# Pacing the last adaLN gate's row products through the two down-projection passes, with scheduling edges to the projection matmuls

A Trainium2 kernel in Tile, reviewed for correctness before it was run.

## The reference

~~~python
import jax
import jax.numpy as jnp
from jax import lax
import numpy as np
D_MODEL = 2048
BATCH = 1
SEQ = 512
DEPTH = 1
D_MIX = D_MODEL
D_RWKV = D_MIX // 2
RWKV_HEAD = 64
RWKV_HEADS = D_RWKV // RWKV_HEAD
D_POOL = D_MIX - D_RWKV
POOL_WINDOWS = (2, 4, 8, 16)
N_POOL_GROUPS = len(POOL_WINDOWS)
POOL_GROUP = D_POOL // N_POOL_GROUPS
DECAY_LORA = max(32, int(round(1.8 * D_RWKV ** 0.5 / 32)) * 32)
AAA_LORA = max(32, int(round(1.8 * D_RWKV ** 0.5 / 32)) * 32)
GATE_LORA = max(32, int(round(0.6 * D_RWKV ** 0.8 / 32)) * 32)
RWKV_SPLITS = (D_RWKV, 2 * D_RWKV, 3 * D_RWKV, 3 * D_RWKV + DECAY_LORA, 3 * D_RWKV + DECAY_LORA + AAA_LORA)
N_RWKV_COLS = 3 * D_RWKV + DECAY_LORA + AAA_LORA + GATE_LORA
D_IN = N_RWKV_COLS + D_POOL
D_FF = ((8 * D_MODEL // 3 + 255) // 256) * 256
CONV_WIDTH = 3
N_MOD = 6
RMS_EPS = 1e-6
GN_EPS = 64e-5
L2_EPS = 1e-12
kernel_name = 'hymba_rwkv7_pool_convffn_adaln'
def _rmsnorm(x, g):
    xf = x.astype(jnp.float32)
    y = xf * lax.rsqrt(jnp.mean(xf * xf, axis=-1, keepdims=True) + RMS_EPS)
    return (y * g.astype(jnp.float32)).astype(x.dtype)
def _token_shift(z):
    return jnp.pad(z, ((0, 0), (1, 0), (0, 0)))[:, :-1]
def _wkv7_scan(r, w, k, v, a, b):
    B, T, H, N = r.shape
    def step(S, inp):
        r_t, w_t, k_t, v_t, a_t, b_t = inp
        sa = jnp.einsum('bhvk,bhk->bhv', S, a_t)
        S = S * w_t[:, :, None, :] + sa[..., None] * b_t[:, :, None, :] + v_t[..., None] * k_t[:, :, None, :]
        y = jnp.einsum('bhvk,bhk->bhv', S, r_t)
        return S, y
    xs = (jnp.moveaxis(r, 1, 0), jnp.moveaxis(w, 1, 0), jnp.moveaxis(k, 1, 0),
          jnp.moveaxis(v, 1, 0), jnp.moveaxis(a, 1, 0), jnp.moveaxis(b, 1, 0))
    S0 = jnp.zeros((B, H, N, N), jnp.float32)
    _, ys = lax.scan(step, S0, xs)
    return jnp.moveaxis(ys, 0, 1)
def _rwkv7_mixer(p, mu, w0, w2, a0, a2, g2, k_k, k_a, r_k, ln_w, ln_b):
    B, T, _ = p.shape
    f32 = jnp.float32
    p = p + mu * (_token_shift(p) - p)
    r, k, v, xw, xa, xg = jnp.split(p, list(RWKV_SPLITS), axis=-1)
    w = -jax.nn.softplus(-(w0 + jnp.tanh(xw) @ w2)) - 0.5
    a = jax.nn.sigmoid(a0 + xa @ a2)
    g = jax.nn.sigmoid(xg) @ g2
    def heads(z):
        return z.reshape(B, T, RWKV_HEADS, RWKV_HEAD)
    kk = heads(k * k_k).astype(f32)
    kk = kk / jnp.maximum(jnp.sqrt(jnp.sum(kk * kk, axis=-1, keepdims=True)), L2_EPS)
    k = k * (1.0 + (a - 1.0) * k_a)
    r_h, k_h, v_h, a_h = heads(r), heads(k), heads(v), heads(a)
    decay = jnp.exp(-jnp.exp(heads(w).astype(f32)))
    y = _wkv7_scan(r_h.astype(f32), decay, k_h.astype(f32), v_h.astype(f32),
                   -kk, kk * a_h.astype(f32))
    mean = jnp.mean(y, axis=-1, keepdims=True)
    var = jnp.mean(jnp.square(y - mean), axis=-1, keepdims=True)
    y = ((y - mean) * lax.rsqrt(var + GN_EPS)).reshape(B, T, D_RWKV)
    y = (y * ln_w.astype(f32) + ln_b.astype(f32)).astype(p.dtype)
    bonus = jnp.sum(r_h * k_h * r_k, axis=-1, keepdims=True) * v_h
    return (y + bonus.reshape(B, T, D_RWKV)) * g
def _pool_mixer(u, pool_w, pool_b, pool_scale):
    B, T, _ = u.shape
    uf = u.astype(jnp.float32).reshape(B, T, N_POOL_GROUPS, POOL_GROUP)
    cs = jnp.cumsum(uf, axis=1)
    pos = jnp.arange(1, T + 1, dtype=jnp.float32)
    outs = []
    for gi, win in enumerate(POOL_WINDOWS):
        c_g = cs[:, :, gi]
        lag = jnp.pad(c_g, ((0, 0), (win, 0), (0, 0)))[:, :T]
        mean = (c_g - lag) / jnp.minimum(pos, win)[None, :, None]
        outs.append(mean - uf[:, :, gi])
    z = jnp.stack(outs, axis=2).astype(u.dtype)
    z = jnp.einsum('btgc,gcd->btgd', z, pool_w) + pool_b
    return z.reshape(B, T, D_POOL) * pool_scale
def _conv_ffn(h, w_up, conv_w, conv_b, w_down):
    T = h.shape[1]
    u = h @ w_up
    up = jnp.pad(u, ((0, 0), (CONV_WIDTH - 1, 0), (0, 0)))
    y = conv_b
    for j in range(CONV_WIDTH):
        y = y + conv_w[j] * up[:, j:j + T]
    val, gate = jnp.split(y, 2, axis=-1)
    return (jax.nn.silu(gate) * val) @ w_down
def setup_inputs(seed: int = 0) -> dict:
    key = jax.random.key(seed)
    ks = jax.random.split(key, 27)
    L = DEPTH
    def nrm(k, shape, scale):
        return jax.random.normal(k, shape, jnp.float32) * scale
    ratio = jnp.arange(D_RWKV, dtype=jnp.float32) / (D_RWKV - 1)
    w0 = (-7.0 + 5.0 * ratio ** 0.85 + 0.5)[None, :] + nrm(ks[5], (L, D_RWKV), 0.1)
    return {
        'x': nrm(ks[0], (BATCH, SEQ, D_MODEL), 1.0),
        'c': nrm(ks[1], (BATCH, D_MODEL), 1.0),
        'w_ada': nrm(ks[2], (L, D_MODEL, N_MOD * D_MODEL), D_MODEL ** -0.5),
        'b_ada': nrm(ks[3], (L, N_MOD * D_MODEL), 0.01),
        'norm1_g': 1.0 + nrm(ks[4], (L, D_MODEL), 0.05),
        'w_in': nrm(ks[6], (L, D_MODEL, D_IN), D_MODEL ** -0.5),
        'mu_shift': jax.random.uniform(ks[7], (L, N_RWKV_COLS), jnp.float32),
        'w0': w0,
        'w2': nrm(ks[8], (L, DECAY_LORA, D_RWKV), 0.5 * DECAY_LORA ** -0.5),
        'a0': nrm(ks[9], (L, D_RWKV), 0.1),
        'a2': nrm(ks[10], (L, AAA_LORA, D_RWKV), AAA_LORA ** -0.5),
        'g2': nrm(ks[11], (L, GATE_LORA, D_RWKV), GATE_LORA ** -0.5),
        'k_k': 0.85 + nrm(ks[12], (L, D_RWKV), 0.05),
        'k_a': 1.0 + nrm(ks[13], (L, D_RWKV), 0.05),
        'r_k': nrm(ks[14], (L, RWKV_HEADS, RWKV_HEAD), 0.1),
        'ln_x_w': 1.0 + nrm(ks[15], (L, D_RWKV), 0.05),
        'ln_x_b': nrm(ks[16], (L, D_RWKV), 0.01),
        'pool_w': nrm(ks[17], (L, N_POOL_GROUPS, POOL_GROUP, POOL_GROUP), POOL_GROUP ** -0.5),
        'pool_b': nrm(ks[18], (L, N_POOL_GROUPS, POOL_GROUP), 0.01),
        'pool_scale': 1.0 + nrm(ks[19], (L, D_POOL), 0.05),
        'w_out': nrm(ks[20], (L, D_MIX, D_MODEL), D_MIX ** -0.5),
        'norm2_g': 1.0 + nrm(ks[21], (L, D_MODEL), 0.05),
        'w_up': nrm(ks[22], (L, D_MODEL, 2 * D_FF), D_MODEL ** -0.5),
        'conv_w': nrm(ks[23], (L, CONV_WIDTH, 2 * D_FF), CONV_WIDTH ** -0.5),
        'conv_b': nrm(ks[24], (L, 2 * D_FF), 0.01),
        'w_down': nrm(ks[25], (L, D_FF, D_MODEL), D_FF ** -0.5),
        'norm_f_g': 1.0 + nrm(ks[26], (D_MODEL,), 0.05),
    }
def reference(x, c, w_ada, b_ada, norm1_g, w_in, mu_shift, w0, w2, a0, a2, g2,
              k_k, k_a, r_k, ln_x_w, ln_x_b, pool_w, pool_b, pool_scale, w_out,
              norm2_g, w_up, conv_w, conv_b, w_down, norm_f_g):
    c_act = jax.nn.silu(c)
    for l in range(DEPTH):
        mod = c_act @ w_ada[l] + b_ada[l]
        sh1, sc1, gt1, sh2, sc2, gt2 = jnp.split(mod[:, None, :], N_MOD, axis=-1)
        h = _rmsnorm(x, norm1_g[l]) * (1.0 + sc1) + sh1
        p = h @ w_in[l]
        y_rwkv = _rwkv7_mixer(p[..., :N_RWKV_COLS], mu_shift[l], w0[l], w2[l], a0[l], a2[l],
                              g2[l], k_k[l], k_a[l], r_k[l], ln_x_w[l], ln_x_b[l])
        y_pool = _pool_mixer(p[..., N_RWKV_COLS:], pool_w[l], pool_b[l], pool_scale[l])
        mix = jnp.concatenate([y_rwkv, y_pool], axis=-1) @ w_out[l]
        x = x + gt1 * mix
        h = _rmsnorm(x, norm2_g[l]) * (1.0 + sc2) + sh2
        x = x + gt2 * _conv_ffn(h, w_up[l], conv_w[l], conv_b[l], w_down[l])
    return _rmsnorm(x, norm_f_g)
_drawn_inputs = setup_inputs
def setup_inputs(seed=0):
    import zlib
    import numpy as np
    out = dict(_drawn_inputs(seed))
    spreads = {}
    factors = {'b_ada': 3.512,
     'w2': 2.745,
     'a0': 5.366,
     'ln_x_w': 4.883,
     'ln_x_b': 46.041,
     'pool_b': 8.0,
     'pool_scale': 2.686,
     'conv_b': 8.0}
    for name, (base, spread) in spreads.items():
        noise = np.random.default_rng([zlib.crc32(name.encode()), seed]).standard_normal(out[name].shape)
        drawn = base * np.exp(spread * noise) if base else spread * noise
        out[name] = jnp.asarray(drawn.astype(out[name].dtype))
    for name, factor in factors.items():
        out[name] = (out[name] * factor).astype(out[name].dtype)
    return out
~~~

## The kernel before

This version passed the check below.

Parts that the change does not touch are left out, as marked.

~~~python
from contextlib import ExitStack
import numpy as np
import concourse.bass as bass
import concourse.tile as tile
from concourse import mybir
from concourse._compat import with_exitstack
F32 = mybir.dt.float32
F32R = mybir.dt.float32r
BF16 = mybir.dt.bfloat16
AF = mybir.ActivationFunctionType
ALU = mybir.AluOpType
PSUM = bass.MemoryType.PSUM
P = 128
T = 512
D = 2048
KT = D // P
NF = 44
NP = 8
NC = 4
C = 64
NK = T // C
NQ = 4
WC = 512
NW = 10
NB = 8
Q = float(np.exp(-0.5))
WINS = (2, 4, 8, 16)
NORD = 5
NSEV = 26
NPC = 4
DK = 4
COLS = {}
_n = 0
for _name, _w in (
    ("b_ada", 96), ("n1", 16), ("n2", 16), ("nf", 16), ("mu", 27), ("w0", 8), ("a0", 8),
    ("kk", 8), ("ka", 8), ("rk", 8), ("lnw", 8), ("lnb", 8), ("pb", 8), ("psc", 8),
    ("cw", 264), ("cb", 88),
):
    COLS[_name] = _n
    _n += _w
NCOL = _n
POOLS = (3, 1, 2, 0)
WIN_ORDER = ["T0", "T1", "T2", "r0", "k0", "v0", "r1", "k1", "v1"]
for _p in range(2, NP):
    WIN_ORDER += [f"r{_p}", f"k{_p}", f"v{_p}"]
POOL_ORDER = [f"u{2 * _g + _i}" for _g in POOLS for _i in range(2)]
MIX_ORDER = [0, 1, 2, 3] + [8 + 2 * _g + _i for _g in POOLS for _i in range(2)] + [4, 5, 6, 7]
NM = 14
@with_exitstack
def block_kernel(ctx, tc, a, out, stop=None, dbg=None):
    nc = tc.nc
    V, S, G, PE = nc.vector, nc.scalar, nc.gpsimd, nc.tensor
    cp = ctx.enter_context(tc.tile_pool(name="const", bufs=1))
    actp = ctx.enter_context(tc.tile_pool(name="act", bufs=1))
    wp = ctx.enter_context(tc.tile_pool(name="wts", bufs=2))
    vec = cp.tile([P, NCOL], F32, tag="vec", name="vec")
    nc.sync.dma_start(vec, a["vec"][:, :])
    cmat = cp.tile([P, 4, P], F32, tag="cmat", name="cmat")
    nc.sync.dma_start(cmat, a["cmat"][:, :, :])
    ident, bones, cent, ones = (cmat[:, i, :] for i in range(4))
    masks = cp.tile([P, 2, C], F32, tag="masks", name="masks")
    nc.sync.dma_start(masks, a["mask2"][:, :, :])
    mlev = cp.tile([P, 2, 64], F32, tag="mlev", name="mlev")
    nc.sync.dma_start(mlev, a["mlev"][:, :, :])
    scanm = cp.tile([P, 2 * NK, C + 1], BF16, tag="scanm", name="scanm")
    nc.gpsimd.memset(scanm, 1.0)
    nc.gpsimd.memset(scanm[:, :, 0:1], 0.0)
    prec = cp.tile([P, 16], F32, tag="prec", name="prec")
    nc.sync.dma_start(prec, a["prec"][:, :])
    def col(name, i):
        return vec[:, COLS[name] + i : COLS[name] + i + 1]
    def cols(name, lo, hi):
        return vec[:, COLS[name] + lo : COLS[name] + hi]
    eps = cp.tile([P, 3], F32, tag="eps", name="eps")
    nc.gpsimd.memset(eps[:, 0:1], 1e-6)
    nc.gpsimd.memset(eps[:, 1:2], 64e-5)
    nc.gpsimd.memset(eps[:, 2:3], 0.0)
    drv = cp.tile([P, 27 + 8 + 8], F32, tag="drv", name="drv")
    V.tensor_scalar(drv[:, 0:27], cols("mu", 0, 27), -1.0, 1.0, op0=ALU.mult, op1=ALU.add)
    V.tensor_scalar(drv[:, 27:35], cols("ka", 0, 8), -1.0, 1.0, op0=ALU.mult, op1=ALU.add)
    V.tensor_mul(drv[:, 35:43], cols("pb", 0, 8), cols("psc", 0, 8))
    mod = cp.tile([P, 96], F32, tag="mod", name="mod")
    gsc1 = cp.tile([P, KT], F32, tag="gsc1", name="gsc1")
    gsc2 = cp.tile([P, KT], F32, tag="gsc2", name="gsc2")
    b1p = cp.tile([P, KT], F32, tag="b1p", name="b1p")
    V.tensor_scalar_add(b1p, cols("b_ada", 16, 32), 1.0)
    mark = [None, None]
    def split_weights(src, eng=V):
        w = src.shape[-1]
        raw = wp.tile([P, WC], F32, tag="wraw", name="wraw", bufs=4)
        nc.sync.dma_start(raw[:, 0:w], src)
        hi = wp.tile([P, WC], F32R, tag="whi", name="whi", bufs=3)
        mark[0] = S.copy(hi[:, 0:w], raw[:, 0:w]).ins
        lo = wp.tile([P, WC], F32R, tag="wlo", name="wlo", bufs=3)
        mark[1] = eng.tensor_tensor(lo[:, 0:w], raw[:, 0:w], hi[:, 0:w].bitcast(F32), op=ALU.subtract).ins
        return hi, lo
    def mm3(ps, wh, wl, xh, xl, start, stop):
        PE.matmul(ps, wh, xh, start=start, stop=False)
        PE.matmul(ps, wh, xl, start=False, stop=False)
        return PE.matmul(ps, wl, xh, start=False, stop=stop)
    def project(ps, src, acts, start=True, stop=True, engs=(V,)):
        n = len(acts)
        for k0 in range(0, n, WC // P):
            nk = min(WC // P, n - k0)
            wh, wl = split_weights(src[:, k0 * P : (k0 + nk) * P], engs[k0 // 4 % len(engs)])
            for kk in range(nk):
                k = k0 + kk
                sl = slice(kk * P, (kk + 1) * P)
                last = mm3(ps, wh[:, sl], wl[:, sl], *acts[k], start=start and k == 0, stop=stop and k == n - 1)
        return last
    def slots(k, tag="a"):
        return (actp.tile([P, T], F32R, tag=f"{tag}h{k}", name=f"{tag}h{k}"),
                actp.tile([P, T], F32R, tag=f"{tag}l{k}", name=f"{tag}l{k}"))
    def split_act(k, src):
        hi, lo = slots(k)
        S.copy(hi, src)
        V.tensor_tensor(lo, src, hi[:, :].bitcast(F32), op=ALU.subtract)
        return hi, lo
    def modulate(hi, lo, tmp, x, rstd, scale, bias):
        V.scalar_tensor_tensor(tmp, x, scale, rstd, op0=ALU.mult, op1=ALU.mult)
        S.activation(hi, tmp, AF.Identity, bias=bias)
        V.scalar_tensor_tensor(lo, tmp, bias, hi.bitcast(F32), op0=ALU.add, op1=ALU.subtract)
    def rms_stats(ps, acts, start=True, stop=True):
        n = acts.shape[1] // P
        for i in range(n):
            PE.matmul(ps[:, i : i + 1], acts[:, i * P : (i + 1) * P], ones[:, 0:1], start=start, stop=stop)
    def rms_rows(pool, ps, n):
        r = pool.tile([P, NC], F32, tag="rstd", name="rstd", bufs=2)
        S.activation(r[:, 0:n], ps[:, 0:n], AF.Sqrt, bias=eps[:, 0:1], scale=1.0 / D)
        V.reciprocal(r[:, 0:n], r[:, 0:n])
        dg = pool.tile([P, n, P], F32, tag="rdiag", name="rdiag", bufs=1)
        for i in range(n):
            V.tensor_scalar_mul(dg[:, i, :], ident, r[:, i : i + 1])
        return dg
    def rms_bcast(psb, dg, n):
        PE.matmul(psb[:, 0 : n * P], ones, dg[:, 0:n, :], start=True, stop=True)
    cact = tc.dram_tile([1, D], F32, name="cact")
    mixd = [tc.dram_tile([P, T], F32, name=f"mixd{i}") for i in range(16)]
    first = {}
    p0ctx = ExitStack()
    p0 = p0ctx.enter_context(tc.tile_pool(name="p0", bufs=1))
    if True:
        cb = p0.tile([P, D], F32, tag="cb", name="cb")
        nc.sync.dma_start(cb, a["c"][0:1, :].partition_broadcast(P))
        S.activation(cb, cb, AF.Silu)
        nc.sync.dma_start(cact, cb[0:1, :])
        su = {}
        rstd = p0.tile([P, T], F32, tag="rs0", name="rs0")
        ps0ctx = ExitStack()
        ps0 = ps0ctx.enter_context(tc.tile_pool(name="ps0", bufs=1, space=PSUM))
        def pf_bank(i):
            return ps0.tile([P, T], F32, tag=f"pf{i}", name=f"pf{i}")
        def ada_row(j):
            wa = p0.tile([P, D], F32, tag="wa", name="wa", bufs=4)
            nc.sync.dma_start(wa, a["ada1"][j, :, :])
            jk = p0.tile([P, D], BF16, tag="jk", name="jk", bufs=1)
            V.scalar_tensor_tensor(jk, wa, 1.0, cb, op0=ALU.mult, op1=ALU.mult, accum_out=mod[:, j : j + 1])
        def feed(banks, src, k, hl):
            n = len(banks)
            for i0 in range(0, n, WC // P):
                m = min(WC // P, n - i0)
                wh, wl = split_weights(src[k, :, i0 * P : (i0 + m) * P])
                for ii in range(m):
                    sl = slice(ii * P, (ii + 1) * P)
                    mm3(banks[i0 + ii], wh[:, sl], wl[:, sl], *hl, start=k == 0, stop=k == KT - 1)
        pu = [pf_bank(i) for i in range(7)]
        xs, H1 = [], []
        acc = p0.tile([P, T], F32, tag="sacc", name="sacc")
        for k in range(KT):
            if k % 2 == 0:
                xt = p0.tile([P, 2, T], F32, tag=f"x{k // 2}", name=f"x{k // 2}")
                nc.sync.dma_start(xt, a["xT"][:, k : k + 2, :])
                xs += [xt[:, 0, :], xt[:, 1, :]]
            ada_row(16 + k)
            V.scalar_tensor_tensor(gsc1[:, k : k + 1], mod[:, 16 + k : 17 + k], b1p[:, k : k + 1],
                                   col("n1", k), op0=ALU.add, op1=ALU.mult)
            hi, lo = slots(k)
            S.activation(hi, xs[k], AF.Copy, scale=gsc1[:, k : k + 1])
            V.scalar_tensor_tensor(lo, xs[k], gsc1[:, k : k + 1], hi[:, :].bitcast(F32), op0=ALU.mult, op1=ALU.subtract)
            H1.append((hi, lo))
            feed(pu, a["winu"], k, H1[k])
            if k == 0:
                S.activation(acc, xs[k], AF.Square)
            else:
                sq = p0.tile([P, T], F32, tag="sq", name="sq", bufs=2)
# ... lines 186 to 192 left out
        S.copy(rstd, psb)
        pu.append(pf_bank(7))
        project(pu[7], a["winu7"], H1)
        for i in range(8):
            t = p0.tile([P, T], F32, tag="us", name="us", bufs=2)
# ... lines 198 to 202 left out
        H = []
        for k in range(KT):
            ada_row(k)
            V.tensor_add(mod[:, k : k + 1], mod[:, k : k + 1], col("b_ada", k))
            h = p0.tile([P, T], F32, tag="h", name="h", bufs=2)
            hi, lo = slots(k)
            modulate(hi[:, :], lo[:, :], h, xs[k], rstd, gsc1[:, k : k + 1], mod[:, k : k + 1])
            H.append((hi, lo))
            feed(pf, a["win0"], k, H[k])
        p0ctx.close()
        actx = ExitStack()
        ra = actx.enter_context(tc.tile_pool(name="ra", bufs=1, reuse_waits="tile"))
        if True:
            def shift(ps, m, dst):
                S.activation(dst, ps, AF.Copy, scale=drv[:, m : m + 1])
                V.scalar_tensor_tensor(dst[:, 1:T], ps[:, 0 : T - 1], col("mu", m), dst[:, 1:T],
                                       op0=ALU.mult, op1=ALU.add)
            WID = {"EM": 2 * (16 + T), "EP": 2 * (16 + T), "K": 2 * (16 + T)}
            def cell(tag, name):
                return ra.tile([P, WID.get(tag, 2 * T)], F32, tag=tag, name=name)
            def two(t):
                return t[:, 0 : 2 * T].rearrange("p (x t) -> p x t", x=2)
            xwa = ra.tile([P, T], F32, tag="xwa", name="xwa")
# ... lines 226 to 229 left out
            for i in range(2):
# ... lines 231 to 233 left out
                hi = ra.tile([P, T], F32R, tag=f"xgh{i}", name=f"xgh{i}")
                S.copy(hi, t)
                xgh.append(hi)
            xg1h, xg2 = xgh
            xg1l = ra.tile([P, T], F32R, tag="xg1l", name="xg1l")
            V.tensor_tensor(xg1l, xg[:, 0, :], xg1h[:, :].bitcast(F32), op=ALU.subtract)
            V.tensor_tensor(xg2[64:96, :], xg[64:96, 1, :], xg2[64:96, :].bitcast(F32), op=ALU.subtract)
            RKV = ("R", "K", "V")
# ... lines 242 to 245 left out
    def load_pw(gi):
        t = ra.tile([P, 2 * T], F32, tag="war", name="pw", bufs=2)
# ... lines 248 to 252 left out
    def pool(gi):
# ... lines 254 to 266 left out
        z = two(cell("INV", "z"))
        V.scalar_tensor_tensor(z, cur[:, :, 16:], 1.0 / win, upad[:, :, 16:], op0=ALU.mult, op1=ALU.subtract)
        V.tensor_mul(z[:, :, 0:win], cur[:, :, 16 : 16 + win], prec[:, None, 0:win].to_broadcast([P, 2, win]))
        dve = V.tensor_sub(z[:, :, 0:win], z[:, :, 0:win], upad[:, :, 16 : 16 + win])
        mx = two(cell("AL", "mxp"))
# ... lines 272 to 280 left out
    psa = psctx.enter_context(tc.tile_pool(name="psa", bufs=1, space=PSUM, reuse_waits="tile"))
    def mmtile():
        return psa.tile([P, T], F32, tag="mm", name="mm", bufs=2)
    def batch():
        return psa.tile([P, 2, T], F32, tag="bt", name="bt", bufs=2)
    def chain():
        return psa.tile([P, 2, T], F32, tag="ch", name="ch")
# ... lines 288 to 291 left out
    HS = (slice(0, 64), slice(64, 128))
    HEADS = [(x, h) for h in range(2) for x in range(2)]
    TURNS = [(x, h) for x in range(2) for h in range(2)]
# ... lines 295 to 298 left out
    sall = ra.tile([P, 2, NK, C], F32, tag="sall", name="sall")
    G.memset(sall, 0.0)
    cq = [None]
    modq = ra.tile([P, 2, 48], F32, tag="modq", name="modq")
    def ada_rest(n0, n1):
        for n in range(n0, n1):
            kq, j = divmod(n, 48)
            if j == 0:
                cq[0] = ra.tile([P, 2 * T], F32, tag="cq", name="cq")
                nc.sync.dma_start(cq[0], cact[0:1, kq * 2 * T : (kq + 1) * 2 * T].partition_broadcast(P))
            wa = ra.tile([P, 2 * T], F32, tag="war", name="war", bufs=2)
            nc.sync.dma_start(wa, a["ada2"][kq, j, :, :])
            V.scalar_tensor_tensor(wa, wa, 1.0, cq[0], op0=ALU.mult, op1=ALU.mult,
                                   accum_out=modq[:, kq, j : j + 1])
    def slab(t):
        return t[:, 0 : 2 * T].rearrange("p (x c t) -> p x c t", x=2, c=NK)
    def rows(t):
        return t[:, 0 : 2 * T].rearrange("p (s t) -> p s t", t=C)
    def lead(t):
# ... lines 318 to 324 left out
    def front(g, rkv):
        r, k, v = rkv
        lws = []
        for x in range(2):
            lw = ra.tile([P, P], F32, tag="lw", name="lw", bufs=2)
            nc.sync.dma_start(lw, a["lora"][2 * g + x, :, 0, :])
            lws.append(lw)
        def c2(name, x):
            return col(name, 2 * g + x)
# ... lines 334 to 344 left out
        for x in range(2):
            act = S.activation(two(al)[:, x, :], psal[:, x, :], AF.Sigmoid, bias=c2("a0", x))
        with tc.issue_after(act.ins):
            act = S.preload_act_table_set("natural_log_exp_and_others")
        n = 2 * NK * (C + 1)
        V.tensor_tensor_scan(sg[:, 0:n], scanm[:, :, :].rearrange("p c t -> p (c t)"), sg[:, 0:n], 0.0,
                             op0=ALU.mult, op1=ALU.add)
        cs = lead(sg)
        mid = ra.tile([P, 2 * NK, 1], F32, tag="mid", name="mid")
# ... lines 354 to 357 left out
        fdec = ra.tile([P, 2 * NK, 1], F32, tag="fdec", name="fdec", bufs=2)
        with tc.issue_after(act.ins):
            S.activation(ep[:, 0:n], sg[:, 0:n], AF.Exp, scale=-Q)
            S.activation(em[:, 0:n], sg[:, 0:n], AF.Exp, scale=Q)
# ... lines 362 to 367 left out
        V.tensor_scalar_max(flat(inv), wide(psn), 1e-24)
        with tc.issue_after(act.ins):
            S.activation(flat(inv), flat(inv), AF.Ln)
            S.activation(flat(inv), flat(inv), AF.Exp, scale=-0.5)
        for x in range(2):
            norm = V.scalar_tensor_tensor(two(inv)[:, x, :], two(k)[:, x, :], c2("kk", x), two(inv)[:, x, :],
                                          op0=ALU.mult, op1=ALU.mult)
        return (al, ep, em, inv, fdec), norm
    def rest(g, rkv, fr):
# ... lines 377 to 380 left out
        ar = ra.tile([P, 2 * NK, 2, C], F32, tag="ar", name="ar")
        arx = ar[:, :, :, :].rearrange("p (x c) w t -> p x c w t", x=2)
        V.scalar_tensor_tensor(ar[:, :, 0, :], rows(inv), -1.0, lead(ep)[:, :, 0:C], op0=ALU.mult, op1=ALU.mult)
        bt = inv
        V.tensor_mul(flat(bt), flat(inv), flat(al))
        V.tensor_mul(rows(bt), rows(bt), lead(em)[:, :, 1:])
        V.tensor_mul(ar[:, :, 1, :], rows(r), lead(ep)[:, :, 1:])
        def scores(src, t):
            out = ra.tile([P, 2, NK, 2, C], F32, tag=f"s{src}", name=f"s{src}")
            for hh in range(2):
# ... lines 391 to 395 left out
                V.tensor_tensor(out[:, :, 4 * hh : 4 * hh + 4, :, :].rearrange("p x c w t -> p x c (w t)"),
                                ps[:, :, :].rearrange("p x (c u) -> p x c u", c=4),
                                masks[:, :, :].rearrange("p w t -> p (w t)")[:, None, None, :].to_broadcast(
                                    [P, 2, 4, 2 * C]), op=ALU.mult)
            return out
        def by_token(tag, src, mat):
# ... lines 402 to 416 left out
        nl = ra.tile([P, 16, 16], F32, tag="nl", name="nl")
        nc.sync.dma_start(nl, dn[:, :, :, :, :].rearrange("s i j a t -> (s i j) a t"))
        X = cell("X", "X")
# ... lines 420 to 441 left out
        sk = ra.tile([P, 2, NK, 2, C], F32, tag="sk", name="sk")
# ... lines 443 to 457 left out
        xyl = ra.tile([P, 2, 16, 16], F32, tag="xyl", name="xyl")
        V.tensor_copy(xyl[:, 1, :, :], nl)
        V.memset(xyl[:, 1, :, :].rearrange("p a t -> p (a t)")[:, 0:256:17], 1.0)
        prod = ra.tile([P, 64], F32, tag="prod", name="prod")
# ... lines 462 to 482 left out
        Y = cell("Y", "Y")
# ... lines 484 to 506 left out
        Y = slab(Y)
# ... lines 508 to 518 left out
        for c in range(NK):
            if c:
                for x, h in TURNS:
                    PE.matmul(pc[ty(h), x, 0:C], arx[HS[h], x, c, 0, :], sall[HS[h], x, c, :], start=True, stop=True)
                R = ra.tile([P, 2, C], F32, tag="rc", name="rc", bufs=2)
                V.tensor_add(R, pc[:, :, 0:C], xv[:, :, c, :])
            else:
                R = xv[:, :, 0, :]
# ... lines 527 to 532 left out
            if c:
                sf = ra.tile([P, 2, C], F32, tag="sf", name="sf")
# ... lines 535 to 578 left out
        for x in range(2):
            lw = ra.tile([P, 2, P], F32, tag="lg", name="lg", bufs=2)
            nc.sync.dma_start(lw, a["lora"][2 * g + x, :, 1:3, :])
            gw = ra.tile([P, 3, P], F32R, tag="gw", name="gw")
# ... lines 583 to 596 left out
    def win_some(pairs, which):
        for p, i in [(p, i) for p in pairs for i in which]:
            ps = win_tile(3 + 3 * p + i)
            t = ra.tile([P, T], F32, tag="spill", name="spill", bufs=2)
# ... lines 601 to 615 left out
    UNDER = {0: POOLS[0:1], 1: POOLS[1:2], 2: POOLS[2:4]}
# ... lines 617 to 619 left out
    for g in range(NQ):
# ... lines 621 to 638 left out
        with hp():
            next(quad, None)
            if g < NQ - 1:
                rkv = [r, k] + load_cells(g + 1, (2,))
        if g < NQ - 1:
            ada_rest(24 * g, 24 * g + 24)
        if g == 2:
            V.tensor_add(mod[:, 32:48], modq[:, 0, 0:16], modq[:, 1, 0:16])
            V.tensor_add(mod[:, 32:48], mod[:, 32:48], cols("b_ada", 32, 48))
    M = []
    def load_mix(i):
        t = wp.tile([P, WC], F32, tag="wraw", name="mxl", bufs=4)
        nc.sync.dma_start(t, mixd[MIX_ORDER[i]])
        M.append(split_act(i, t))
    for i in range(NM):
        load_mix(i)
    part = []
    for f in range(NW):
# ... lines 657 to 660 left out
        project(ps, a["wout"][f, :, 0 : NM * P], M)
        V.scalar_tensor_tensor(xt[:, f % 2, :], ps, mod[:, 32 + f : 33 + f], xt[:, f % 2, :], op0=ALU.mult, op1=ALU.add)
        d = tc.dram_tile([P, T], F32, name=f"part{f}")
        nc.sync.dma_start(d, xt[:, f % 2, :])
        part.append(d)
    ada_rest(72, 96)
    V.tensor_add(mod[:, 48:80], modq[:, 0, 16:48], modq[:, 1, 16:48])
    V.tensor_add(mod[:, 48:80], mod[:, 48:80], cols("b_ada", 48, 80))
    V.scalar_tensor_tensor(gsc2, mod[:, 64:80], 1.0, cols("n2", 0, 16), op0=ALU.add, op1=ALU.mult)
    M += last_mix
    psctx.close()
# ... lines 672 to 674 left out
    rb = ctx.enter_context(tc.tile_pool(name="rb", bufs=1, reuse_waits="tile"))
    psm = ctx.enter_context(tc.tile_pool(name="psm", bufs=8, space=PSUM, reuse_waits="tile"))
    HT = T // 2
    H2 = [(rb.tile([P, T], F32R, tag=f"hh{k}", name=f"hh{k}"), rb.tile([P, T], F32R, tag=f"hl{k}", name=f"hl{k}"))
          for k in range(KT)]
    x2d = [tc.dram_tile([P, T], F32, name=f"x2d{f}") for f in range(KT)]
    actd = [tc.dram_tile([P, T], F32, name=f"actd{j}") for j in range(NF)]
    def stage(name):
        st = ExitStack()
        return st, st.enter_context(tc.tile_pool(name=name, bufs=1, reuse_waits="tile"))
    def bank():
        return psm.tile([P, T], F32, tag="b", name="b")
    def half(acts, hf):
        sl = slice(hf * HT, (hf + 1) * HT)
        return [(h[:, sl], l[:, sl]) for h, l in acts]
    def sumsq(acc, src, lo, hi, fresh):
        if fresh:
            S.activation(acc[:, lo:hi], src, AF.Square)
        else:
            t = rx.tile([P, T], F32, tag="h2", name="sqx", bufs=2)
            S.activation(t[:, lo:hi], src, AF.Square)
            V.tensor_add(acc[:, lo:hi], acc[:, lo:hi], t[:, lo:hi])
    def residual(f, ps, gate, acc, lo, hi, fresh):
        V.scalar_tensor_tensor(x2[f][:, lo:hi], ps, gate, x2[f][:, lo:hi], op0=ALU.mult, op1=ALU.add)
        sumsq(acc, x2[f][:, lo:hi], lo, hi, fresh)
    def norm_rows(acc):
# ... lines 701 to 707 left out
    def second_norm(hf, rstd, k):
        hs = slice(hf * HT, (hf + 1) * HT)
        t = rx.tile([P, T], F32, tag="h2", name="h2", bufs=2)[:, 0:HT]
        hi, lo = H2[k]
        modulate(hi[:, hs], lo[:, hs], t, x2[k][:, hs], rstd, gsc2[:, k : k + 1], mod[:, 48 + k : 49 + k])
    def up_first(hf, k):
        hs = slice(hf * HT, (hf + 1) * HT)
        wh, wl = split_weights(a["wup0"][k, :, :], G if hf == 0 and k % 2 else V)
        for i in range(4):
            sl = slice(i * P, (i + 1) * P)
            mm3(ups[i][:, hs], wh[:, sl], wl[:, sl], H2[k][0][:, hs], H2[k][1][:, hs], start=k == 0, stop=k == KT - 1)
    def conv(c, j, tag):
        y = rb.tile([P, T], F32, tag=tag, name=tag, bufs=2)
        S.activation(y, c, AF.Identity, bias=col("cb", j), scale=col("cw", 176 + j))
        V.scalar_tensor_tensor(y[:, 1:T], c[:, 0 : T - 1], col("cw", 88 + j), y[:, 1:T], op0=ALU.mult, op1=ALU.add)
        V.scalar_tensor_tensor(y[:, 2:T], c[:, 0 : T - 2], col("cw", j), y[:, 2:T], op0=ALU.mult, op1=ALU.add)
        return y
    def gate_pair(j, yv, yg):
# ... lines 726 to 728 left out
    def gated(j, cv, cg):
        gate_pair(j, conv(cv, j, "t0"), conv(cg, NF + j, "t1"))
    rxctx, rx = stage("rx")
    acc = rx.tile([P, T], F32, tag="acc", name="acc")
    x2 = []
    for f in range(KT):
        t = rx.tile([P, T], F32, tag=f"x2_{f}", name=f"x2_{f}")
        nc.sync.dma_start(t, part[f] if f < NW else a["xT"][:, f, :])
        x2.append(t)
    for f in range(NW):
        ps = bank()
        project(ps, a["wout"][f, :, NM * P :], M[NM:])
        residual(f, ps, mod[:, 32 + f : 33 + f], acc, 0, T, f == 0)
    def out_half(hf, f, engs=(V,)):
        ps = bank()[:, 0:HT]
        project(ps, a["wout"][f, :, :], half(M, hf), engs=engs)
        residual(f, ps, mod[:, 32 + f : 33 + f], acc, hf * HT, (hf + 1) * HT, False)
    for f in range(NW, KT):
        out_half(0, f)
# ... lines 748 to 778 left out
    def slot(i):
        return actp.tile([P, T], F32R, tag=f"a{'hl'[i // 16]}{i % 16}", name="tk")
    HK = KT // 2
    TK = []
    def token_sums(i):
        bb = up.tile([P, 2, T], F32, tag="raw", name="bb", bufs=2)
# ... lines 785 to 787 left out
        tt = up.tile([P, 2, T], F32, tag=("sh", "sl")[i % 2], name="tt", bufs=2)
        t1, t2, t3, t4 = (tt[:, q // 2, (q % 2) * HT : (q % 2 + 1) * HT] for q in range(4))
        G.tensor_tensor(t1, bb[:, 0, HT:], bb[:, 0, 0:HT], op=ALU.subtract)
        G.tensor_tensor(t3, bb[:, 1, HT:], bb[:, 0, HT:], op=ALU.subtract)
        G.tensor_tensor(t2, bb[:, 1, HT:], t1, op=ALU.subtract)
        G.tensor_tensor(t4, t2, bb[:, 1, 0:HT], op=ALU.subtract)
        return tt
    def token_split(i, tt):
        got = []
        for q in range(2):
            hi, lo = slot(2 * i + q), slot(16 + 2 * i + q)
            S.copy(hi, tt[:, q, :])
            V.tensor_tensor(lo, tt[:, q, :], hi[:, :].bitcast(F32), op=ALU.subtract)
            got += half([(hi, lo)], 0) + half([(hi, lo)], 1)
        TK.append(got)
    tts = [token_sums(i) for i in range(4)]
    at = 0
    for j in range(2, NORD):
        tiles = []
        for i in range(2):
            ps = bank()
            last = project(ps, a["wup"][2 * j + i - 4, :, :], H2)
            tiles.append(ps)
            for _ in range((1, 1, 2, 1, 2, 1)[2 * j + i - 4]):
                with tc.issue_after(mark[0]), tc.issue_after(mark[1]):
                    token_split(at, tts[at])
                at += 1
                if at + 3 < HK:
                    tts.append(token_sums(at + 3))
        gated(j, *tiles)
    W2 = 2 * P
    def load_four(n):
        raw = up.tile([P, 4, W2], F32, tag="raw", name="raw", bufs=2)
        nc.sync.dma_start(raw, a["wups"][n // NPC, n % NPC, :, :, :])
        return raw
    def weight_sums(raw):
        sa = wp.tile([P, WC], F32, tag="wraw", name="sums", bufs=4)[:, :].rearrange("p (n w) -> p n w", n=2)
        sb2 = wp.tile([P, WC], F32, tag="wlo", name="sums", bufs=3)[:, :].rearrange("p (n w) -> p n w", n=2)
# ... lines 826 to 829 left out
    def parts(tag, srcs):
        m = sum(t.shape[1] for t in srcs)
        hi = up.tile([P, m, W2], F32R, tag=tag + "h", name=tag + "h", bufs=2)
        lo = up.tile([P, m, W2], F32R, tag=tag + "l", name=tag + "l", bufs=2)
        n = 0
        for t in srcs:
            sl = slice(n, n + t.shape[1])
            act = S.copy(hi[:, sl, :], t)
            dve = V.tensor_tensor(lo[:, sl, :], t, hi[:, sl, :].bitcast(F32), op=ALU.subtract)
            n += t.shape[1]
        return [(hi[:, i, :], lo[:, i, :]) for i in range(m)], (act, dve)
    def product(q, c, w, xs_):
        for i in range(2):
            sl = slice(i * P, (i + 1) * P)
            mm3(q, w[0][:, sl], w[1][:, sl], *xs_[i], start=c == 0 and i == 0, stop=c == NPC - 1 and i == 1)
    def combine(q):
        cv = up.tile([P, T], F32, tag="cv", name="cv")
        cg = up.tile([P, T], F32, tag="cg", name="cg")
        u = up.tile([P, 3, HT], F32, tag="u", name="u")
        A1, B1 = slice(0, HT), slice(HT, T)
        S.copy(cg[:, A1], q[1])
        V.tensor_tensor(cv[:, A1], cg[:, A1], q[2], op=ALU.add)
# ... lines 852 to 855 left out
        V.tensor_tensor(cv[:, B1], u[:, 2, :], q[3], op=ALU.add)
        V.scalar_tensor_tensor(cg[:, A1], u[:, 1, :], -1.0, q[4], op0=ALU.mult, op1=ALU.subtract)
        return cv, cg
    def plain_tiles():
        for j in range(NORD + NSEV, NF):
            yv = None
            for i in range(2):
                ps = bank()
                for k0 in range(0, KT, WC // P):
                    k1 = k0 + WC // P
                    project(ps, a["wup"][2 * (j - NSEV) + i - 4, :, k0 * P : k1 * P], H2[k0:k1],
                            start=k0 == 0, stop=k1 == KT)
                    if k1 == KT:
                        y = conv(ps, j + NF * i, f"t{i}")
                        if i:
                            gate_pair(j, yv, y)
                        yv = y
                    yield
    NST = NSEV * NPC
    others = plain_tiles()
# ... lines 876 to 879 left out
    for n in range(NST):
        c = n % NPC
        if n + 1 < NST:
# ... lines 883 to 885 left out
            if n + 2 < NST:
                raws.append(load_four(n + 2))
        with tc.issue_after(marks[0].ins), tc.issue_after(marks[1].ins):
            sw, _ = parts("s", sums)
        (a22, a11, a12), (s1, s3, s2, s4) = pw, sw
        ks = (2 * c, 2 * c + 1)
        b11, b21, b22 = half([H2[k] for k in ks], 0), half([H2[k + HK] for k in ks], 0), half([H2[k + HK] for k in ks], 1)
        t1, t2, t3, t4 = ([TK[k][i] for k in ks] for i in range(4))
        if c == 0:
            q = {}
# ... lines 896 to 899 left out
        if n >= 2:
            next(others, None)
        for m, w, xs_ in ((6, s2, t2), (7, s3, t3), (5, s1, t1), (3, s4, b22)):
            if c == 0:
                q[m] = bank()[:, 0:HT]
            product(q[m], c, w, xs_)
        if c == NPC - 1:
            gated(NORD + n // NPC, *combine(q))
        if n + 1 < NST:
            sums, pw = nsums, npw
    for _ in others:
        pass
    upctx.close()
    rxctx, rx = stage("rd")
    x2 = []
    for f in range(KT):
        t = rx.tile([P, T], F32, tag=f"x2_{f}", name=f"x2_{f}")
        nc.sync.dma_start(t, x2d[f])
        x2.append(t)
    acc = rx.tile([P, T], F32, tag="acc", name="acc")
    def gate(f):
        return mod[:, 80 + f : 81 + f]
    def act_tiles(k0):
        got = []
        for k in range(k0, k0 + DK):
            t = wp.tile([P, WC], F32, tag="wraw", name="ald", bufs=4)
            nc.sync.dma_start(t, actd[k])
            got.append(split_act(k % KT, t))
        return got
    def down(ps, f, k0, n, acts, start, stop):
        project(ps, a["wdn"][f, :, k0 * P : (k0 + n) * P], acts, start=start, stop=stop)
    def finish(hf, k, rstd):
        hs = slice(hf * HT, (hf + 1) * HT)
        V.scalar_tensor_tensor(x2[k][:, hs], x2[k][:, hs], col("nf", k), rstd, op0=ALU.mult, op1=ALU.mult)
        nc.sync.dma_start(out[:, k, hs], x2[k][:, hs])
    modg = cp.tile([P, 4, KT], F32, tag="modg", name="modg")
    def ada_gate2(kq, js):
        cb = rb.tile([P, T], F32, tag="t0", name="cb2", bufs=2)
        nc.sync.dma_start(cb, cact[0:1, kq * T : (kq + 1) * T].partition_broadcast(P))
        for j in js:
            wa = rb.tile([P, T], F32, tag="t1", name="wa3", bufs=2)
            nc.sync.dma_start(wa, a["ada3"][kq, j, :, :])
            V.scalar_tensor_tensor(wa, wa, 1.0, cb, op0=ALU.mult, op1=ALU.mult, accum_out=modg[:, kq, j : j + 1])
    pss = [bank() for _ in range(NB)]
    for k0 in range(0, NF, DK):
        A = act_tiles(k0)
        n = k0 // DK
        if 1 <= n <= 8:
            ada_gate2((n - 1) // 2, range(8 * ((n - 1) % 2), 8 * ((n - 1) % 2) + 8))
        if n == 9:
            V.tensor_add(modg[:, 0, :], modg[:, 0, :], modg[:, 1, :])
            V.tensor_add(modg[:, 2, :], modg[:, 2, :], modg[:, 3, :])
            V.tensor_add(modg[:, 0, :], modg[:, 0, :], modg[:, 2, :])
            V.tensor_add(mod[:, 80:96], modg[:, 0, :], cols("b_ada", 80, 96))
        for f in range(NB):
            down(pss[f], f, k0, DK, A, k0 == 0, k0 + DK == NF)
            if k0 + DK == NF:
                residual(f, pss[f], gate(f), acc, 0, T, f == 0)
    pss = [bank() for _ in range(NB)]
    KL = NF - 2 * DK
    for k0 in range(0, KL, DK):
        A = act_tiles(k0)
        for f in range(NB):
            down(pss[f], NB + f, k0, DK, A, k0 == 0, k0 + DK == KL)
            if k0 + DK == KL:
                V.scalar_tensor_tensor(x2[NB + f], pss[f], gate(NB + f), x2[NB + f], op0=ALU.mult, op1=ALU.add)
    A = act_tiles(KL) + act_tiles(KL + DK)
    for hf in range(2):
        for n in range(NB):
            f = NB + n
            if hf and n == 1:
                dg = norm_rows(acc[:, 0:HT])
            if hf and n == 2:
                rstd = norm_bcast(dg)
            if hf:
                for k in range(max(3 * (n - 2), 0), min(3 * (n - 1), KT) if n < 7 else KT):
                    finish(0, k, rstd)
            ps = bank()[:, 0:HT]
            down(ps, f, KL, 2 * DK, half(A, hf), True, True)
            residual(f, ps, gate(f), acc, hf * HT, (hf + 1) * HT, False)
    rstd = norm_bcast(norm_rows(acc[:, HT:T]))
    for k in range(KT):
        finish(1, k, rstd)
    rxctx.close()
def pack(x, c, w_ada, b_ada, norm1_g, w_in, mu_shift, w0, w2, a0, a2, g2, k_k, k_a, r_k, ln_x_w, ln_x_b,
         pool_w, pool_b, pool_scale, w_out, norm2_g, w_up, conv_w, conv_b, w_down, norm_f_g):
    f = np.float32
    A = lambda t: np.asarray(t, f)
    C = np.ascontiguousarray
    o = {}
    def tall(v):
        return A(v).reshape(-1, P).T
    vec = np.zeros((P, NCOL), f)
    def put(name, v):
        v = tall(v)
        vec[:, COLS[name] : COLS[name] + v.shape[1]] = v
    put("b_ada", b_ada[0]); put("n1", norm1_g[0]); put("n2", norm2_g[0]); put("nf", norm_f_g)
    mu = np.zeros(27 * P, f)
    mu[: 3360] = A(mu_shift[0])
    mu[3360:3424] = np.tile(mu[3328:3360], 2)
    put("mu", mu)
    put("w0", w0[0]); put("a0", a0[0]); put("kk", k_k[0]); put("ka", k_a[0]); put("rk", A(r_k[0]).reshape(-1))
    put("lnw", ln_x_w[0]); put("lnb", ln_x_b[0]); put("pb", A(pool_b[0]).reshape(-1)); put("psc", pool_scale[0])
    put("cw", A(conv_w[0]).reshape(-1)); put("cb", conv_b[0])
    o["vec"] = vec
    o["c"] = A(c)
    o["xT"] = C(A(x)[0].T.reshape(KT, P, T).transpose(1, 0, 2))
    wa = A(w_ada[0]).T.reshape(96, P, D)
    o["ada1"] = C(wa[:32])
    o["ada2"] = C(wa[32:80].reshape(48, P, 2, 2 * T).transpose(2, 0, 1, 3))
    o["ada3"] = C(wa[80:].reshape(16, P, 4, T).transpose(2, 0, 1, 3))
    wi = A(w_in[0])
    starts = {"T0": 3072, "T1": 3200, "T2": 3328}
# ... lines 1013 to 1029 left out
    o["wout"] = ftiles(C(A(w_out[0]).reshape(KT, P, D)[MIX_ORDER]).reshape(D, D))
    wu = A(w_up[0]).reshape(D, 2, NF, P).transpose(0, 2, 1, 3).reshape(D, 88 * P)
    n0, n1 = 2 * NORD * P, 2 * (NORD + NSEV) * P
    o["wup"] = ftiles(np.concatenate([wu[:, 4 * P : n0], wu[:, n1:]], 1))
# ... lines 1034 to 1047 left out
    eye = np.eye(P, dtype=f)
    bo = (i[:, None] // 64 == i[None] // 64).astype(f)
    o["cmat"] = C(np.stack([eye, bo, eye - bo / f(64), np.ones((P, P), f)], 1))
    ti = (i % 64)[:, None]
    ss = np.arange(64)[None]
    o["mask2"] = C(np.stack([(ti < ss).astype(f), (ti <= ss).astype(f)], 1))
    ml = np.zeros((P, 2, 64), f)
    for n, kb in enumerate((4, 5)):
        tt = (i % 64)[:, None]
        ml[:, n] = ((tt >> kb) % 2 == 1) & ((ss >> kb) == (tt >> kb) - 1)
    o["mlev"] = ml
    o["prec"] = C(np.broadcast_to(1.0 / np.arange(1, 17, dtype=f), (P, 16)))
    return o
def kernel(**inputs):
    import concourse.bacc as bacc
    from concourse.bass_utils import run_bass_kernel_spmd
    arrays = pack(**inputs)
    nc = bacc.Bacc("TRN2", target_bir_lowering=False, num_devices=1)
    args = {
        n: nc.dram_tensor(n, v.shape, mybir.dt.from_np(v.dtype), kind="ExternalInput").ap()
        for n, v in arrays.items()
    }
    out = nc.dram_tensor("out", (P, KT, T), F32, kind="ExternalOutput").ap()
# ... lines 1071 to 1076 left out
~~~

## The change

The gate for the FFN residual needs 64 row products (16 columns in 4 quarters of `c`), which used to be issued in bursts of eight per `act_tiles` step on the Vector engine. The new version issues one product after every second `down` call, with one row of weights loaded ahead. It ties each product to the matmul just issued through a NoSync edge, so that the products do not crowd out the weight splits. The first eight gate columns are finished during the first pass and the other eight during the second, each before the residual that reads them.

~~~diff
--- before.py
+++ after.py
@@ -1,5 +1,6 @@
 from contextlib import ExitStack
+import itertools
 import numpy as np
 import concourse.bass as bass
 import concourse.tile as tile
 from concourse import mybir
@@ -84,8 +85,12 @@
     gsc2 = cp.tile([P, KT], F32, tag="gsc2", name="gsc2")
     b1p = cp.tile([P, KT], F32, tag="b1p", name="b1p")
     V.tensor_scalar_add(b1p, cols("b_ada", 16, 32), 1.0)
     mark = [None, None]
+    beats = []
+    def in_step(op, beat):
+        tc.add_manual_dep(op.ins, beat.name, mybir.DependencyInfo(mybir.DependencyClass.NoSync,
+                                                                  mybir.DependencyReason.DATA), reason="pace")
     def split_weights(src, eng=V):
         w = src.shape[-1]
         raw = wp.tile([P, WC], F32, tag="wraw", name="wraw", bufs=4)
         nc.sync.dma_start(raw[:, 0:w], src)
@@ -106,8 +111,9 @@
             for kk in range(nk):
                 k = k0 + kk
                 sl = slice(kk * P, (kk + 1) * P)
                 last = mm3(ps, wh[:, sl], wl[:, sl], *acts[k], start=start and k == 0, stop=stop and k == n - 1)
+            beats.append(last.ins)
         return last
     def slots(k, tag="a"):
         return (actp.tile([P, T], F32R, tag=f"{tag}h{k}", name=f"{tag}h{k}"),
                 actp.tile([P, T], F32R, tag=f"{tag}l{k}", name=f"{tag}l{k}"))
@@ -932,36 +938,51 @@
         hs = slice(hf * HT, (hf + 1) * HT)
         V.scalar_tensor_tensor(x2[k][:, hs], x2[k][:, hs], col("nf", k), rstd, op0=ALU.mult, op1=ALU.mult)
         nc.sync.dma_start(out[:, k, hs], x2[k][:, hs])
     modg = cp.tile([P, 4, KT], F32, tag="modg", name="modg")
-    def ada_gate2(kq, js):
-        cb = rb.tile([P, T], F32, tag="t0", name="cb2", bufs=2)
-        nc.sync.dma_start(cb, cact[0:1, kq * T : (kq + 1) * T].partition_broadcast(P))
-        for j in js:
-            wa = rb.tile([P, T], F32, tag="t1", name="wa3", bufs=2)
-            nc.sync.dma_start(wa, a["ada3"][kq, j, :, :])
-            V.scalar_tensor_tensor(wa, wa, 1.0, cb, op0=ALU.mult, op1=ALU.mult, accum_out=modg[:, kq, j : j + 1])
+    def ada_gate2(js):
+        loaded = []
+        for kq in range(4):
+            cb = rb.tile([P, T], F32, tag="t0", name="cb2", bufs=2)
+            nc.sync.dma_start(cb, cact[0:1, kq * T : (kq + 1) * T].partition_broadcast(P))
+            for j in js:
+                wa = rb.tile([P, T], F32, tag="t1", name="wa3", bufs=2)
+                nc.sync.dma_start(wa, a["ada3"][kq, j, :, :])
+                loaded.append((wa, cb, modg[:, kq, j : j + 1]))
+                if len(loaded) == 2:
+                    yield loaded.pop(0)
+        yield loaded.pop(0)
+    rows = itertools.chain(ada_gate2(range(NB)), ada_gate2(range(NB, KT)))
+    def gate_step(n):
+        if n % 2 or n < 6:
+            return
+        row = next(rows, None)
+        if row:
+            wa, cb, got = row
+            in_step(V.scalar_tensor_tensor(wa, wa, 1.0, cb, op0=ALU.mult, op1=ALU.mult, accum_out=got), beats[-1])
+        done = (n - 4) // 2
+        if done in (4 * NB, 4 * KT):
+            lo = done // 4 - NB
+            r = slice(lo, lo + NB)
+            V.tensor_add(modg[:, 0, r], modg[:, 0, r], modg[:, 1, r])
+            V.tensor_add(modg[:, 2, r], modg[:, 2, r], modg[:, 3, r])
+            V.tensor_add(modg[:, 0, r], modg[:, 0, r], modg[:, 2, r])
+            V.tensor_add(mod[:, 80 + lo : 80 + lo + NB], modg[:, 0, r], cols("b_ada", 80 + lo, 80 + lo + NB))
     pss = [bank() for _ in range(NB)]
     for k0 in range(0, NF, DK):
         A = act_tiles(k0)
-        n = k0 // DK
-        if 1 <= n <= 8:
-            ada_gate2((n - 1) // 2, range(8 * ((n - 1) % 2), 8 * ((n - 1) % 2) + 8))
-        if n == 9:
-            V.tensor_add(modg[:, 0, :], modg[:, 0, :], modg[:, 1, :])
-            V.tensor_add(modg[:, 2, :], modg[:, 2, :], modg[:, 3, :])
-            V.tensor_add(modg[:, 0, :], modg[:, 0, :], modg[:, 2, :])
-            V.tensor_add(mod[:, 80:96], modg[:, 0, :], cols("b_ada", 80, 96))
         for f in range(NB):
             down(pss[f], f, k0, DK, A, k0 == 0, k0 + DK == NF)
+            gate_step(k0 // DK * NB + f)
             if k0 + DK == NF:
                 residual(f, pss[f], gate(f), acc, 0, T, f == 0)
     pss = [bank() for _ in range(NB)]
     KL = NF - 2 * DK
     for k0 in range(0, KL, DK):
         A = act_tiles(k0)
         for f in range(NB):
             down(pss[f], NB + f, k0, DK, A, k0 == 0, k0 + DK == KL)
+            gate_step((NF + k0) // DK * NB + f)
             if k0 + DK == KL:
                 V.scalar_tensor_tensor(x2[NB + f], pss[f], gate(NB + f), x2[NB + f], op0=ALU.mult, op1=ALU.add)
     A = act_tiles(KL) + act_tiles(KL + DK)
     for hf in range(2):
~~~

## The check

The check is the build for the chip, then a run in the instruction-level simulator with its race detector on. The run must end, and the outputs must be finite and agree with the reference within bounds. The ways it can end:

A. it passes
B. a data race: two accesses to the same memory (SBUF, PSUM or DRAM) that nothing orders, a PSUM bank conflict among them
C. a semaphore race: a wait that different increments can meet, or an increment or clear that is not ordered with a wait and can change what the wait sees
D. deadlock or hang: instructions wait on each other for ever, whether the build finds the cycle, the simulator stops, or the run times out
E. NaN or inf turns up in an output or on the way
F. wrong values: finite, but they differ from the reference by more than the check allows
G. a read of memory that was never written or still holds another tile's data, or an access out of bounds
H. the build refuses the kernel: no space, an operand or instruction that the hardware rules do not allow, or a check of the builder such as low-precision accumulation
I. the chip stops the program with an error

## The review, before the run

**Counts against uses.** `gate_step` acts on even `n >= 6`. The two loops pass `k0 // DK * NB + f`, which runs 0 to 87, and `(NF + k0) // DK * NB + f`, which runs 88 to 159. No value is skipped or repeated, so the m-th row falls at n = 4 + 2m and `done = (n - 4) // 2` equals m.

Each `ada_gate2` generator appends 32 rows. It yields 31 in the loop and one at the end, so the chain gives 64 rows.

- `done == 32` falls at n = 68, with `lo = 0`. It writes `mod[:, 80:88]`. The first reader is `residual(f, ..., gate(f), ...)` in the last step, at n = 80 to 87.
- `done == 64` falls at n = 132, with `lo = 8`. It writes `mod[:, 88:96]`. The first reader of `gate(NB + f)` is at n = 152.
- Past n = 132, `next(rows, None)` gives None and `done` matches neither value.

**Uninitialised reads.** The first group fills `modg[:, 0:4, 0:8]` and the second fills columns 8 to 15. The adds read only `r`, so they never touch an unwritten column. The order of the sums, (0+1)+(2+3)+bias, is unchanged, so the numerics match the previous version.

**Slot `t1`, two buffers.** The first `next` loads rows 0 and 1 and issues product 0. Apart from the first and last call of each generator, a call loads row m+1 and then issues product m. Row m+1 takes the slot of row m-1, whose product was issued one call earlier. Two tiles are live at most, and the write-after-read is an ordinary tracked tile dependency. At the change of generator, product 31 is already issued when the second generator loads its first two rows.

**Slot `t0`, two buffers.** When `cb` for quarter kq+1 is loaded, one row of quarter kq is still pending, so two are live. Quarter kq+2 reuses the slot of kq only after that pending row has been issued. The earlier users of `t0` and `t1` are the conv outputs, which all precede this stage.

**The NoSync edge.** This deserves the least trust. `in_step` calls `tc.add_manual_dep(op.ins, beat.name, ...)`. The edge runs from the Vector product to the matmul named by `beats[-1]`, so the product comes later. `beats[-1]` is the last matmul of the `down` call just made, so the edge points backward in program order.

The edge crosses engines, whereas the `tc.issue_after` uses elsewhere stay on one engine. A builder rule against that would surface at build time. No data passes over the edge: the product touches `wa`, `cb` and `modg`, while the matmul touches PSUM, `whi`/`wlo` and the activations. The missing semaphore therefore cannot cause a race.

**Deadlock.** A row DMA waits for the product two rows earlier, and that product waits for an earlier matmul. The matmul needs weight, activation and PSUM slots, none of which uses `t0` or `t1`. Second-pass banks wait for first-pass residuals. Those need product 32, which is tied to the matmul of n = 68, so no cycle closes.

**Python scope.** `rows = itertools.chain(...)` rebinds the earlier helper `def rows(t)`. The visible callers are in the mixer (`rest`), whose PSUM context closed long before, and no visible later code calls it. `mm3` already returned the matmul object, and `.ins` is read from other instruction results in the same way. `beats.append(last.ins)` runs after the inner loop has set `last`.

**Shapes and space.** `a["ada3"]` is (4, 16, P, T), and the indices `kq < 4`, `j < 16` fit. The `b_ada` slices end at 96, its width. No new tile is allocated, and PSUM use is unchanged.

The values, slots and order all check out. What remains is the builder's handling of a NoSync edge across engines.

Chances: A 84, B 3, C 1, D 4, E 1, F 2, G 1, H 3, I 1.

Forecast: A

## The result

The version passed the check. It also gave the right result on a Trainium2 chip.

## An earlier try

An earlier version of this change read memory that it had not written, or went out of bounds:

~~~text
RuntimeError: Attempt to read data for sbuf tensor mod_85 (id: 14) accessed memory that's uninitialized
~~~

From that version to this one:

~~~diff
--- before.py
+++ after.py
@@ -1,10 +1,11 @@
 from contextlib import ExitStack
+import itertools
 import numpy as np
 import concourse.bass as bass
 import concourse.tile as tile
 from concourse import mybir
 from concourse._compat import with_exitstack
 F32 = mybir.dt.float32
 F32R = mybir.dt.float32r
 BF16 = mybir.dt.bfloat16
 AF = mybir.ActivationFunctionType
@@ -944,48 +945,49 @@
             cb = rb.tile([P, T], F32, tag="t0", name="cb2", bufs=2)
             nc.sync.dma_start(cb, cact[0:1, kq * T : (kq + 1) * T].partition_broadcast(P))
             for j in js:
                 wa = rb.tile([P, T], F32, tag="t1", name="wa3", bufs=2)
                 nc.sync.dma_start(wa, a["ada3"][kq, j, :, :])
                 loaded.append((wa, cb, modg[:, kq, j : j + 1]))
                 if len(loaded) == 2:
                     yield loaded.pop(0)
         yield loaded.pop(0)
-    def gate_step(rows, n, js):
+    rows = itertools.chain(ada_gate2(range(NB)), ada_gate2(range(NB, KT)))
+    def gate_step(n):
         if n % 2 or n < 6:
             return
         row = next(rows, None)
         if row:
             wa, cb, got = row
             in_step(V.scalar_tensor_tensor(wa, wa, 1.0, cb, op0=ALU.mult, op1=ALU.mult, accum_out=got), beats[-1])
-        if n == 4 + 2 * 4 * len(js):
-            r = slice(js[0], js[-1] + 1)
+        done = (n - 4) // 2
+        if done in (4 * NB, 4 * KT):
+            lo = done // 4 - NB
+            r = slice(lo, lo + NB)
             V.tensor_add(modg[:, 0, r], modg[:, 0, r], modg[:, 1, r])
             V.tensor_add(modg[:, 2, r], modg[:, 2, r], modg[:, 3, r])
             V.tensor_add(modg[:, 0, r], modg[:, 0, r], modg[:, 2, r])
-            V.tensor_add(mod[:, 80 + js[0] : 81 + js[-1]], modg[:, 0, r], cols("b_ada", 80 + js[0], 81 + js[-1]))
-    rows = ada_gate2(range(NB))
+            V.tensor_add(mod[:, 80 + lo : 80 + lo + NB], modg[:, 0, r], cols("b_ada", 80 + lo, 80 + lo + NB))
     pss = [bank() for _ in range(NB)]
     for k0 in range(0, NF, DK):
         A = act_tiles(k0)
         for f in range(NB):
             down(pss[f], f, k0, DK, A, k0 == 0, k0 + DK == NF)
-            gate_step(rows, k0 // DK * NB + f, range(NB))
+            gate_step(k0 // DK * NB + f)
             if k0 + DK == NF:
                 residual(f, pss[f], gate(f), acc, 0, T, f == 0)
     pss = [bank() for _ in range(NB)]
     KL = NF - 2 * DK
-    rows = ada_gate2(range(NB, KT))
     for k0 in range(0, KL, DK):
         A = act_tiles(k0)
         for f in range(NB):
             down(pss[f], NB + f, k0, DK, A, k0 == 0, k0 + DK == KL)
-            gate_step(rows, k0 // DK * NB + f, range(NB, KT))
+            gate_step((NF + k0) // DK * NB + f)
             if k0 + DK == KL:
                 V.scalar_tensor_tensor(x2[NB + f], pss[f], gate(NB + f), x2[NB + f], op0=ALU.mult, op1=ALU.add)
     A = act_tiles(KL) + act_tiles(KL + DK)
     for hf in range(2):
         for n in range(NB):
             f = NB + n
             if hf and n == 1:
                 dg = norm_rows(acc[:, 0:HT])
             if hf and n == 2:
~~~

## Why

The change rests on a due date: each group of gate columns must be finished, in code order, before the first instruction that reads it.

**The counter.** `gate_step` acts on even `n >= 6` and takes one row per call, so row m is used at n = 4 + 2m. The first pass supplies n = 0 to 87 through `k0 // DK * NB + f`. The second supplies 88 to 159 through `(NF + k0) // DK * NB + f`, since 44 / 4 = 11 and 11 * 8 = 88.

- `done` is 32 at n = 68, and `mod[:, 80:88]` is written there. Its first reader is the residual at n = 80.
- `done` is 64 at n = 132, and `mod[:, 88:96]` is written there. Its first reader, `gate(NB + f)` with f = 0, is at n = 152.

**The earlier try.** It restarted the count in the second pass with `gate_step(rows, k0 // DK * NB + f, range(NB, KT))`. It finished a group at `n == 4 + 2 * 4 * len(js)`, which is 68 in both passes.

The first pass has eleven steps and reads its columns from n = 80, so 68 was in time. The second has nine steps, because `KL = NF - 2 * DK` is 36, and reads from n = 64. The instructions for f = 0 to 3, at n = 64 to 67, read columns 88 to 91 of `mod`. They stand in the code before the adds that write those columns.

A read traced before its write gets no wait on that write. The simulator reported uninitialised memory in `mod_85`. The message gives no column; 88 to 91 is the count from the code.

The final version does not restart the count. Rows of the second group begin at n = 70, inside the first pass, so the group ends 20 calls before its first reader.

**Slots.** `t1` has two buffers. Apart from the first and last call of each generator, a call loads row m + 1 and then traces product m. The slot of row m + 1 held row m - 1, whose product was traced one call earlier. `if len(loaded) == 2: yield loaded.pop(0)` keeps the number in hand at two or fewer. `t0` also holds two: one row of quarter kq is pending when the `cb` of quarter kq + 1 is loaded.

**Partial sums.** The adds read only columns `r` of `modg`, and all four quarters of those columns come from the 32 rows just finished. With `lo = done // 4 - NB`, the slices are 0:8 and then 8:16. The order of additions is the same as before the change.

**The edge.** `in_step(..., beats[-1])` ties a Vector product to the last matmul of the `down` call just traced, so it points backward. The dependencies that Tile tracks on tiles order the data; no value passes over the edge.

Second-pass banks wait for first-pass residuals. Those residuals wait for rows tied to matmuls no later than n = 68, so no cycle forms. The builder accepted the edge across engines: both versions contain it, and the earlier one reached the simulator.

**The name `rows`.** It replaces the helper `def rows(t)`. All code after that line in `block_kernel` is printed, and none of it calls the helper. The bodies of `norm_rows` and `norm_bcast`, which it does call, are left out; that they do not call the helper rests on the pass.

**Not settled.** No run of the new schedule leaves the edge out or puts three rows in flight, so neither its need nor its effect on pace is shown. No timing is shown (not run). How far 20 calls of margin could shrink is known only from the count.

## On a chip

A read after a write on one engine matters on a chip: the Trainium skill's page "VectorE: DVE Perf Modes" reports stale reads on trn2 between consecutive Vector instructions with no semaphore, and here the `modg` adds follow products that write `accum_out`. The code leaves that order to Tile, which tracks the dependency and generates the semaphores. This version also gave the right result on a Trainium2 chip, so nothing wrong showed there. Whether the pacing gains time there is not run.

## The review in hindsight

The forecast was right. The step that decided it was the first one: "the m-th row falls at n = 4 + 2m", followed by the two completion points, n = 68 and n = 132, set against the first readers at n = 80 and n = 152. That is the comparison the earlier try fails. With the second pass counted from zero, the same arithmetic gives completion at 68 against a first reader at 64.

The slot counts were closed by counting loads against products, and the direction of the edge by the quoted call; the pass agrees with both. The review also saw that `rows` replaces a helper.

One point of emphasis did not match the record. The review named the NoSync edge as the place that "deserves the least trust", yet both versions contain that edge and the builder took it in both. The earlier try's failure came from the completion schedule, which the review had worked through for this version and rightly found sound. The review also gave no margin: the second group finishes 20 calls early, while a count restarted in the second pass, with its first row at n = 6, finishes it too late.

## What to carry to other kernels

When work is spread over the trips of a loop, write down the trip at which each result is complete and the trip at which it is first read, separately for every loop that uses the same schedule. A shorter loop can make the completion point fall after the first reader: here the completion point 68 was early enough for a pass that reads from 80 and too late for one that reads from 64. A framework that derives waits from code order does not rescue a read traced before its write, as the uninitialised read of `mod` showed.
